# A change to a kernel

A Trainium2 kernel in raw Bass. Each change is traced through the code before it is run; then its result is given, and at the end why.

## The inputs

From the reference program:

~~~python
D_MODEL = 2048
BATCH = 1
SEQ = 256
DEPTH = 1
MLA_HEADS = 8
MLA_Q_RANK = 512
MLA_KV_RANK = 256
MLA_NOPE_DIM = 128
MLA_ROPE_DIM = 64
MLA_V_DIM = 128
MLA_QK_DIM = MLA_NOPE_DIM + MLA_ROPE_DIM
MLA_Q_BLOCK = 128
MOBA_HEADS = 8
MOBA_HEAD_DIM = 128
MOBA_BLOCK = 256
MOBA_TOPK = 3
MOBA_Q_CHUNK = 32
MLA_WIDTH = MLA_HEADS * MLA_V_DIM
MOBA_WIDTH = MOBA_HEADS * MOBA_HEAD_DIM
MIX_WIDTH = MLA_WIDTH + MOBA_WIDTH
IN_SPLITS = (MLA_Q_RANK, MLA_KV_RANK, MLA_ROPE_DIM, MOBA_WIDTH, MOBA_WIDTH, MOBA_WIDTH)
IN_PROJ_DIM = sum(IN_SPLITS)
FFN_DIM = 5632
ROPE_THETA = 10000.0
NORM_EPS = 1e-6
NEG_INF = -1e30
kernel_name = "hymba_mla_moba_macaron_block"
_drawn_inputs = setup_inputs
def setup_inputs(seed: int = 0) -> dict:
    key = jax.random.key(seed)
    ks = jax.random.split(key, 24)
    def w(k, fan_in, fan_out):
        return jax.random.normal(k, (DEPTH, fan_in, fan_out), jnp.float32) * fan_in ** -0.5
    def g(k, n):
        return 1.0 + 0.02 * jax.random.normal(k, (DEPTH, n), jnp.float32)
    return {
        "x": jax.random.normal(ks[0], (BATCH, SEQ, D_MODEL), jnp.float32),
        "ffn1_pre_g": g(ks[1], D_MODEL),
        "ffn1_w_gate": w(ks[2], D_MODEL, FFN_DIM),
        "ffn1_w_up": w(ks[3], D_MODEL, FFN_DIM),
        "ffn1_w_down": w(ks[4], FFN_DIM, D_MODEL),
        "ffn1_post_g": g(ks[5], D_MODEL),
        "mix_pre_g": g(ks[6], D_MODEL),
        "w_in": w(ks[7], D_MODEL, IN_PROJ_DIM),
        "mla_q_norm_g": g(ks[8], MLA_Q_RANK),
        "mla_kv_norm_g": g(ks[9], MLA_KV_RANK),
        "mla_w_uq": w(ks[10], MLA_Q_RANK, MLA_HEADS * MLA_QK_DIM),
        "mla_w_ukv": w(ks[11], MLA_KV_RANK, MLA_HEADS * (MLA_NOPE_DIM + MLA_V_DIM)),
        "mla_out_g": g(ks[12], MLA_WIDTH),
        "moba_out_g": g(ks[13], MOBA_WIDTH),
        "w_out": w(ks[14], MIX_WIDTH, D_MODEL),
        "mix_post_g": g(ks[15], D_MODEL),
        "ffn2_pre_g": g(ks[16], D_MODEL),
        "ffn2_w_gate": w(ks[17], D_MODEL, FFN_DIM),
        "ffn2_w_up": w(ks[18], D_MODEL, FFN_DIM),
        "ffn2_w_down": w(ks[19], FFN_DIM, D_MODEL),
        "ffn2_post_g": g(ks[20], D_MODEL),
    }
def setup_inputs(seed=0):
    import zlib
    import numpy as np
    out = dict(_drawn_inputs(seed))
    spreads = {}
    factors = {'ffn1_pre_g': 3.056,
     'ffn1_post_g': 4.423,
     'mla_q_norm_g': 6.387,
     'mla_kv_norm_g': 4.056,
     'mla_out_g': 22.667,
     'moba_out_g': 21.73,
     'mix_post_g': 10.629,
     'ffn2_pre_g': 19.875,
     'ffn2_post_g': 35.069}
    for name, (base, spread) in spreads.items():
        noise = np.random.default_rng([zlib.crc32(name.encode()), seed]).standard_normal(out[name].shape)
        drawn = base * np.exp(spread * noise) if base else spread * noise
        out[name] = __import__('jax').numpy.asarray(drawn.astype(out[name].dtype))
    for name, factor in factors.items():
        out[name] = (out[name] * factor).astype(out[name].dtype)
    return out
~~~

## The kernel

This version passes the check below. Parts that the changes do not touch are left out, as marked.

~~~python
from collections import namedtuple
from contextlib import ExitStack
import numpy as np
import concourse.bass as bass
from concourse import mybir
P = 128
TILES = 2
TOKENS = P * TILES
D = 2048
DC = D // P
FFN = 5632
FB = 256
N_FB = FFN // FB
FC = FFN // P
HEADS = 8
HD = 128
ROPE = 64
Q_RANK, KV_RANK = 512, 256
QC, KVC = Q_RANK // P, KV_RANK // P
BANK = 512
# ... lines 21 to 33 left out
IN_BLOCKS, UQ_BLOCKS, UKV_BLOCKS, OUT_BLOCKS = 8, 4, 4, 4
# ... lines 35 to 37 left out
DOWN1 = GU1 + 4 * N_FB
DP = 32
IN = DOWN1 + DP
UQ = IN + 4 * IN_BLOCKS
UKV = UQ + UQ_BLOCKS
OUT = UKV + UKV_BLOCKS
GU2 = OUT + 4 * OUT_BLOCKS
DOWN2 = GU2 + 4 * N_FB
# ... lines 46 to 57 left out
T_UQ = T_QK + 4
T_UKV = T_UQ + UQ_BLOCKS
T_GU2 = T_UKV + UKV_BLOCKS
K_GU1 = T_GU1
# ... lines 62 to 68 stand in the diff
ACT = mybir.ActivationFunctionType
F32 = mybir.dt.float32
F32R = mybir.dt.float32r
BF16 = mybir.dt.bfloat16
Piece = namedtuple("Piece", "index slot fills split")
PLAIN = 4
def fills_before(first):
    return first // RAW - (2 * (UNITS - 1) + DP // RAW) * (first >= IN)
def piece(first, i=0, step=0):
# ... lines 78 to 81 left out
def unit_behind(v):
    return unit_at(v.half + v.odd, 1 - v.odd)
def down_chunks(n):
    return 2 * D_CHUNKS + 2 * (n % HALF)
L1, L2, L3, L4 = range(PLAIN)
LAST_UNIT = unit_at((UNITS - 2) // 2, 1)
O_P3, O_P1, O_P7, O_P6, O_P2, O_P5, O_P4 = range(5, 12)
# ... lines 89 to 98 left out
D_GROUPS = 4
# ... lines 100 to 105 left out
def build_layer(nc, x, xT_in, stream, paired, gains, post_gains, rope, out):
    ctx = ExitStack()
    with ctx:
        def sb(name, shape, dt=F32, stack=ctx):
            return stack.enter_context(nc.sbuf_tensor(name, shape, dt))
        def sem(name):
            return ctx.enter_context(nc.semaphore(name))
# ... lines 113 to 150 left out
        with ExitStack() as s:
            hid_split = sb("hid_split", [P, 2, 2, 2, TOKENS], F32R, s)
# ... lines 153 to 156 left out
        with ExitStack() as s:
            sb("junk_at", [P, 2, 2, 2, TOKENS], F32, s)
            junk = sb("junk", [P, D], BF16, s)
# ... lines 160 to 170 left out
        with ExitStack() as s:
            scaled = sb("scaled", [P, TILES, D], F32, s)
# ... lines 173 to 181 left out
        gain_row = sb("gain_row", [P, D])
# ... lines 183 to 185 left out
        with ExitStack() as s:
            part1 = sb("part1", [P, TILES, BANK], F32, s)
            part0 = sb("part0", [P, TILES, BANK], F32, s)
        sumsq = sb("sumsq", [P, TILES, 4])
        var = sb("var", [P, 10, TILES])
# ... lines 191 to 201 left out
        banks = ctx.enter_context(nc.psum_tensor("banks", [P, 8, BANK], F32))
# ... lines 203 to 218 left out
        piece_used = sem("piece_used")
        tile0_done = sem("tile0_done")
        rows_ready = sem("rows_ready")
        quad_turned = sem("quad_turned")
        act_hi_ready = sem("act_hi_ready")
        act_ready = sem("act_ready")
        squared = sem("squared")
# ... lines 226 to 261 left out
        side_hi_ready = sem("side_hi_ready")
        side_ready = sem("side_ready")
        end_kept = sem("end_kept")
        end_step = sem("end_step")
# ... lines 266 to 271 stand in the diff
        last_var_ready = sem("last_var_ready")
        last_rs_ready = sem("last_rs_ready")
        scores_ready = sem("scores_ready")
        peaked = sem("peaked")
# ... lines 276 to 288 left out
        def tile_of(t):
            return slice(t * P, (t + 1) * P)
        def quarter(k):
            return slice(k * BANK, (k + 1) * BANK)
        def down_banks(half, t):
            return ((6, 0), (2, 4))[half][t]
# ... lines 295 to 336 left out
        def per_unit(stage, u, count, n):
            return u * count + (ffn(stage) * count * (UNITS - 1) - count + n)
# ... lines 339 to 383 left out
        def rs_of(job, t=TILES - 1):
# ... lines 385 to 387 left out
        def _(sp):
# ... lines 389 to 471 left out
            def load_down_stage(stage, gain_row_use):
# ... lines 473 to 477 left out
                for n in range(1, D_STEPS):
# ... lines 479 to 492 left out
                    last = group == D_GROUPS - 1
# ... lines 494 to 546 left out
            for t in range(TILES):
                for k in range(4):
                    sp.wait_ge(rows_ready, 24 + 4 * t + k + 1)
                    sp.dma_start(out_dram[:, t, quarter(k)], rows[:, t, quarter(k)]).then_inc(stored, 16)
            sp.wait_ge(stored, 16 * 4 * TILES)
        @block.gpsimd
        def _(pool):
# ... lines 554 to 562 left out
            steps, sums = [0], [0]
            def step(ins):
                ins.then_inc(var_ready, 1)
                steps[0] += 1
                pool.wait_ge(var_ready, steps[0])
            def inverse_rms(job, parts, width, factor, col=0):
                c = factor ** -2
                for n in range(parts):
                    for t in range(TILES):
                        sums[0] += 1
                        pool.wait_ge(squared, sums[0])
                        one = slice(t, t + 1)
                        if n == 0:
                            step(nc.gpsimd.tensor_scalar(var[:, job, one], sumsq[:, one, col], c / width, c * EPS,
                                                         ALU.mult, ALU.add))
# ... lines 578 to 583 stand in the diff
            def add_quads(stage, v):
                pool.wait_ge(sum_ready, per_unit(stage, v.u, 2, 1))
                nc.gpsimd.dma_start(quad_raw(R12), paired[bass.ds(quad_row(stage, v, R11), 1), :, :]
                                    .rearrange("o p n -> (o p) n"), accum_op=ALU.add).then_inc(sum1_landed, 16)
                pool.wait_ge(lo_ready, made(stage, v.u, O_P6))
                nc.gpsimd.dma_start(quad_raw(R11), paired[bass.ds(quad_row(stage, v, R21), 1), :, :]
                                    .rearrange("o p n -> (o p) n"), accum_op=ALU.add).then_inc(sum4_landed, 16)
# ... lines 591 to 616 left out
        def _(act):
# ... lines 618 to 633 left out
            def square(of, scratch, tile, col):
                if squares[0]:
                    act.wait_ge(squared, squares[0])
                nc.scalar.activation(scratch, of, ACT.Square, accum_out=sumsq[:, tile, col:col + 1])\
                  .then_inc(squared, 1)
                squares[0] += 1
            def gate(stage, b, parity):
                first, job = (B_GU1, R_PRE1) if stage == GU1 else (B_GU2, R_PRE2)
# ... lines 642 to 646 left out
            def plain_high(stage, v, k):
                if k == L1 and v.first:
                    free = stage + 7
                elif k == L1:
                    free = used(stage, v.u - 1, L3)
                elif k == L2 and v.first:
                    free = stage + 8
                elif k == L2:
                    free = used(stage, v.u - 1, L4)
                else:
                    free = used(stage, v.u, {L3: L1, L4: L2}[k])
                turn = plain_turn(v, k)
                act.wait_ge(plain_landed[turn], plain_fills(stage, v, k) * 16)
                act.wait_ge(piece_used, free)
                nc.scalar.activation(w_hi[:, turn, :], plain_raw(v, k), ACT.Copy).then_inc(hi_ready, 1)
            def operand_high(stage, v, op):
                if op in (O_P3, O_P1, O_P2):
                    q = OP_RAW[op]
                    act.wait_ge(pair_landed[q], v.u * 16 + 16 * ffn(stage) * QUAD_LOADS)
                if op == O_P3 and not v.first:
                    act.wait_ge(piece_used, used(stage, v.u - 1, O_P2))
                elif op == O_P1 and not v.first:
                    act.wait_ge(piece_used, used(stage, v.u - 1, O_P4))
                elif op == O_P7:
                    act.wait_ge(sum_ready, per_unit(stage, v.u, 2, 1))
                    act.wait_ge(op_used, per_unit(stage, v.u, 3, OP_COUNT[O_P1]))
                elif op == O_P6:
                    act.wait_ge(sum_ready, per_unit(stage, v.u, 2, 2))
                    act.wait_ge(op_used, per_unit(stage, v.u, 3, OP_COUNT[O_P3]))
                elif op == O_P5:
                    act.wait_ge(sum1_landed, per_unit(stage, v.u, 16, 16))
                    act.wait_ge(op_used, per_unit(stage, v.u, 3, OP_COUNT[O_P7]))
                elif op == O_P2:
                    act.wait_ge(piece_used, used(stage, v.u, O_P6))
                elif op == O_P4:
                    act.wait_ge(sum4_landed, per_unit(stage, v.u, 16, 16))
                    act.wait_ge(piece_used, used(stage, v.u, O_P5))
                nc.scalar.activation(op_hi[OP_SLOT[op]][:, :], op_raw(op), ACT.Copy)\
                  .then_inc(hi_ready if op in MADE else op_hi_ready, 1)
            def keep_part(stage, v, to, op):
                if op == O_P1 and not v.first:
                    act.wait_ge(taken, v.u * 4 + 2 * (B_GU1 if stage == GU1 else B_GU2))
                if op in USED:
                    act.wait_ge(piece_used, used(stage, v.u, op))
                else:
                    act.wait_ge(op_used, per_unit(stage, v.u, 3, OP_COUNT[op]))
                nc.scalar.copy(to, banks[:, OP_BANK[op], :]).then_inc(part_kept, 1)
# ... lines 694 to 698 left out
            def unit(stage, v, last=False):
                u = v.u
                if not v.first:
                    gate_mixed(stage, u * 2 - 1, part0, per_unit(stage, u - 1, 4, 3))
                operand_high(stage, v, O_P7)
                operand_high(stage, v, O_P6)
# ... lines 705 to 717 stand in the diff
                gate_mixed(stage, u * 2, part1, per_unit(stage, u, 4, 1))
                if not last:
                    operand_high(stage, unit_behind(v), O_P3)
                keep_hidden(stage, u * 2 + 1, u * 2)
                if not last:
                    operand_high(stage, unit_behind(v), O_P1)
            def keep_hidden(stage, b, order):
                first = T_GU1 if stage == GU1 else T_GU2
                act.wait_ge(turned, order + (first + 1))
                nc.scalar.copy(hidT[:, bass.ds(2 * b, 2), :],
                               banks[:, 4, :].rearrange("p (c n) -> p c n", c=2)).then_inc(kept, 1)
# ... lines 729 to 793 left out
            def down_operand_high(gu_stage, stage, n):
                group, op = down_group(n), D_ORDER[n % len(D_ORDER)]
                if n == 0:
                    act.wait_ge(piece_used, used(gu_stage, LAST_UNIT.u, O_P4))
# ... lines 798 to 801 left out
                else:
                    act.wait_ge(down_sum_ready, down_sum(stage, group, {O_P7: 1, O_P5: 2, O_P6: 3, O_P4: 4}[op]))
                nc.scalar.activation(op_split_at(0), down_raw(op), ACT.Copy).then_inc(down_hi_ready, 1)
            def side_high(stage, group, k):
                if group == 0:
                    act.wait_ge(piece_used, stage)
# ... lines 808 to 820 left out
            def square_down(stage, half):
                done = (half + 1) * HALF
                for t in range(TILES):
                    if t == 0:
                        act.wait_ge(tile0_done, done + (DP + OUT_BLOCKS if stage == DOWN2 else 0))
                    else:
# ... lines 827 to 832 stand in the diff
                act.wait_ge(plain_landed[pc.split], 16 * (pc.fills + 1))
                for j in range(2):
                    cols = slice(j * D // 2, (j + 1) * D // 2)
                    nc.scalar.activation(w_hi[:, pc.split, cols], raw[:, pc.slot, cols], ACT.Copy)                      .then_inc(last_hi_ready, 1)
# ... lines 837 to 844 left out
            def down_proj(gu_stage, stage):
                take_pair_down(stage, 0)
                down_operand_high(gu_stage, stage, 0)
                side_high(stage, 0, SIDE_A11)
                take_pair_down(stage, 1)
                side_high(stage, 0, SIDE_SUMS)
                gate_mixed(gu_stage, N_FB - 1, part0, per_unit(gu_stage, UNITS - 1, 4, 3))
                for n in range(1, D_STEPS + 1):
                    half, i = (n - 1) // D_HALF, (n - 1) % D_HALF
                    ahead = HALF * half + i + 2
                    pc = down_piece_of(stage, ahead)
                    last = stage == DOWN2 and ahead == DP - 1
                    if not last:
                        take_high_down(pc)
                    if n < D_STEPS:
                        down_operand_high(gu_stage, stage, n)
                    if not last:
                        hid_high_down(pc, ahead)
                    group, op = down_group(n), D_ORDER[n % len(D_ORDER)]
                    if n == 2:
                        keep_hidden(gu_stage, N_FB - 2, N_FB - 1)
                    if op == O_P1 and n < D_STEPS:
                        side_high(stage, group, SIDE_SUMS)
                    elif op == O_P3:
                        side_high(stage, group, SIDE_REST)
                    elif op == O_P7 and group % 2:
                        keep_end(stage, half)
                    elif op == O_P4 and group < D_GROUPS - 1:
                        side_high(stage, group + 1, SIDE_A11)
                    if n == D_HALF:
                        take_pair_down(stage, HALF)
                        square_down(stage, 0)
                        take_pair_down(stage, HALF + 1)
# ... lines 878 to 1004 left out
            def square_out(n):
                for t in range(TILES):
                    if t == 0:
                        act.wait_ge(tile0_done, DP + n + 1)
                    else:
                        act.wait_ge(piece_used, OUT + 4 * n + 4)
                    square(result(n, t), junk[:, 0:BANK], t, n)
            def mix_out():
# ... lines 1013 to 1022 left out
                take_high(piece(GU2))
                square_out(OUT_BLOCKS - 1)
                take_high(piece(GU2 + 1))
            act.dma_start(gain[:, :], gains).then_inc(gains_landed, 16)
# ... lines 1027 to 1033 stand in the diff
            attention()
            mix_out()
            gate_up(GU2, 3)
            down_proj(GU2, DOWN2)
            take_high_last(down_piece_of(DOWN2, DP - 1))
            square_last()
        @block.vector
        def _(dve):
            def take_low(pc, width=PIECE):
                dve.wait_ge(hi_ready, pc.index + 1)
                nc.vector.tensor_tensor(w_lo[:, pc.split, 0:width], raw[:, pc.slot, 0:width],
                                        w_hi[:, pc.split, 0:width], ALU.subtract).then_inc(lo_ready, 1)
            def turn_low(turn, k, chunks=range(4)):
                for j in chunks:
                    c = 4 * k + j
                    if turn == 0 and k == 0:
                        dve.wait_ge(act_hi_ready, j + 1)
                    elif j % 2 == 0:
                        dve.wait_ge(act_hi_ready, DC * turn + c + 2)
                    nc.vector.scalar_tensor_tensor(
                        out=act_split(turn, c)[1], in0=turned_chunk(turn, c),
                        scalar=gain[:, DC * turn + c:DC * turn + c + 1], in1=act_split(turn, c)[0], op0=ALU.mult, op1=ALU.subtract).then_inc(act_ready, 1)
            def multiply_hidden(stage, b, parity):
                turns, job, before = (T_GU1, R_PRE1, 0) if stage == GU1 else (T_GU2, R_PRE2, N_FB)
                if not (isinstance(b, int) and b == 0):
                    dve.wait_ge(turned, turns + b)
                for t in range(TILES):
                    dve.wait_ge(silu_ready, b * 2 + (2 * before + t + 1))
                    nc.vector.scalar_tensor_tensor(
                        out=hid[:, t, :], in0=result(parity, t)[:, FB:], scalar=rs[:, job, t:t + 1],
                        in1=silu[:, t, :], op0=ALU.mult, op1=ALU.mult).then_inc(taken, 1)
            def plain_low(stage, v, k):
                turn = plain_turn(v, k)
                dve.wait_ge(hi_ready, made(stage, v.u, k))
                nc.vector.tensor_tensor(w_lo[:, turn, :], plain_raw(v, k), w_hi[:, turn, :], ALU.subtract)\
                  .then_inc(lo_ready, 1)
            def operand_low(stage, v, op):
                if op in MADE:
                    dve.wait_ge(hi_ready, made(stage, v.u, op))
                else:
                    dve.wait_ge(op_hi_ready, per_unit(stage, v.u, 3, OP_COUNT[op]))
# ... lines 1075 to 1077 left out
            def sum3(stage, v):
                dve.wait_ge(pair_landed[R12], v.u * 16 + 16 * ffn(stage) * QUAD_LOADS)
                nc.vector.tensor_tensor(quad_raw(R22), quad_raw(R22), quad_raw(R12), ALU.add).then_inc(sum_ready, 1)
            def sum2(stage, v):
                dve.wait_ge(sum_ready, per_unit(stage, v.u, 2, 1))
                nc.vector.tensor_tensor(quad_raw(R11), quad_raw(R11), quad_raw(R22), ALU.add).then_inc(sum_ready, 1)
            def join_part(part, t, other, op=ALU.add):
                nc.vector.tensor_tensor(part[:, t, :], part[:, t, :], other, op).then_inc(parts_joined, 1)
            def mix_block(stage, u, part, bank, behind, joined, sign=ALU.add):
                job = R_PRE1 if stage == GU1 else R_PRE2
                dve.wait_ge(piece_used, used(stage, u, behind))
                dve.wait_ge(parts_joined, per_unit(stage, u, 4, joined))
                for t in range(TILES):
                    nc.vector.scalar_tensor_tensor(
                        out=part[:, t, :], in0=banks[:, bank + t, :], scalar=rs[:, job, t:t + 1],
                        in1=part[:, t, :], op0=ALU.mult, op1=sign).then_inc(block_mixed, 1)
            def multiply_mixed(stage, order, part, mixes):
                turns, before = (T_GU1, 0) if stage == GU1 else (T_GU2, N_FB)
                dve.wait_ge(turned, order + turns)
                for t in range(TILES):
                    dve.wait_ge(block_mixed, mixes + t)
                    dve.wait_ge(silu_ready, order * 2 + (2 * before + t + 1))
                    nc.vector.tensor_tensor(hid[:, t, :], part[:, t, FB:], silu[:, t, :], ALU.mult).then_inc(taken, 1)
            def unit(stage, v, last=False):
                u = v.u
                if not v.first:
                    mix_block(stage, u - 1, part0, 0, L4, 4)
                sum2(stage, v)
                if not v.first:
# ... lines 1107 to 1126 stand in the diff
                    operand_low(stage, unit_behind(v), O_P3)
                dve.wait_ge(piece_used, used(stage, u, O_P4))
                join_part(part0, 1, banks[:, Z_BANK, :])
                if not last:
                    operand_low(stage, unit_behind(v), O_P1)
                    sum3(stage, unit_behind(v))
            def spread_rs(stage):
                job = R_PRE1 if stage == GU1 else R_PRE2
# ... lines 1135 to 1143 left out
            def norm_pairs(stage):
                dve.wait_ge(rs_turned, ffn(stage) + 1)
                dve.wait_ge(norm_step, 5 * ffn(stage) + 1)
                for a in range(PAIRS):
                    both = normed[:, a, :, :].rearrange("p (k t) n -> p k (t n)", k=2)
                    row = banks[:, X_BANK, 0:TOKENS].unsqueeze(1).to_broadcast([P, 2, TOKENS])
                    ins = nc.vector.tensor_tensor(both, both, row, ALU.mult)
# ... lines 1151 to 1174 left out
            def add_residual(job, turn, scale_last, following=None):
                def add(k, t):
                    if k == 0:
                        scale_last(t)
                        dve.wait_ge(rows_landed[t], 16 * 2)
                        dve.wait_ge(rs_ready, rs_of(job, t))
                        dve.wait_ge(y_scaled, scaled_parts[job] - 1 + t)
                    nc.vector.scalar_tensor_tensor(
                        out=rows[:, t, quarter(k)], in0=scaled[:, t, quarter(k)], scalar=rs[:, job, t:t + 1],
                        in1=rows[:, t, quarter(k)], op0=ALU.mult, op1=ALU.add).then_inc(rows_ready, 1)
                for k in range(4):
                    for t in range(TILES):
                        add(k, t)
                    if k >= 1:
                        if k == 3:
                            take_low(piece(following + 2))
                        turn_low(turn, k - 1)
                    if k == 1:
                        take_low(piece(following + 1))
                take_low(piece(following + 3))
                turn_low(turn, 3)
# ... lines 1196 to 1205 left out
            def finish():
                def add_part(t, n):
# ... lines 1208 to 1210 left out
                    nc.vector.tensor_scalar(var[:, R_POST2, t:t + 1], sumsq[:, t, 1 + n:2 + n], 4.0 / D,
                                            var[:, R_POST2, t:t + 1], ALU.mult, ALU.add).then_inc(last_var_ready, 1)
                    nc.vector.tensor_tensor(scaled[:, t, quarter(2 + n)], banks[:, down_banks(1, t) + n, :],
                                            gain_row[:, quarter(2 + n)], ALU.mult).then_inc(y_scaled, 1)
                def add(t, k):
                    nc.vector.scalar_tensor_tensor(
                        out=rows[:, t, quarter(k)], in0=scaled[:, t, quarter(k)], scalar=rs[:, R_POST2, t:t + 1],
                        in1=rows[:, t, quarter(k)], op0=ALU.mult, op1=ALU.add).then_inc(rows_ready, 1)
                dve.wait_ge(var_ready, VAR_STEPS)
                for t in range(TILES):
# ... lines 1221 to 1223 left out
                    dve.wait_ge(y_scaled, 8 + 2 * OUT_BLOCKS + 2 * t)
# ... lines 1225 to 1227 left out
            def gate_up(stage):
# ... lines 1229 to 1241 left out
                split_pairs(stage)
                v = unit_at(0, 0)
                dve.wait_ge(pair_ready, ffn(stage) + 1)
# ... lines 1245 to 1251 stand in the diff
                    unit(stage, unit_at(i, 1))
                    unit(stage, unit_at(i + 1, 0))
                unit(stage, LAST_UNIT, True)
            def take_low_down(pc):
                dve.wait_ge(hi_ready, pc.index + 1)
                nc.vector.tensor_tensor(w_lo[:, pc.split, :], raw[:, pc.slot, :], w_hi[:, pc.split, :],
                                        ALU.subtract).then_inc(lo_ready, 1)
            def hid_low_down(stage, pc, n):
                dve.wait_ge(hid_hi_ready, DP * down(stage) + n + 1)
                c = down_chunks(n)
                nc.vector.tensor_tensor(hid_split[:, pc.split, 1], hidT[:, c:c + 2, :],
                                        hid_split[:, pc.split, 0], ALU.subtract).then_inc(hid_lo_ready, 1)
# ... lines 1264 to 1286 left out
            def sum_sides(stage, group):
                hid_at, to = hid_pairs(group), side_sums(group)
                step = 3 * (D_GROUPS * down(stage) + group)
# ... lines 1290 to 1298 left out
            def side_low(stage, group, k):
                dve.wait_ge(side_hi_ready, side(stage, group, k))
                if k == SIDE_SUMS:
                    ins = nc.vector.tensor_tensor(sums_lo[:, :, :, :], side_sums(group)[:, :, :, :],
                                                  sums_hi[:, :, :, :], ALU.subtract)
                else:
                    ins = nc.vector.tensor_tensor(side_of(side_lo, k), hid_side(group, k), side_of(side_hi, k),
                                                  ALU.subtract)
                ins.then_inc(side_ready, 1)
            def end_sum(stage, half, to, bank_of, other, step):
                dve.wait_ge(end_step, 4 * (2 * down(stage) + half) + step)
# ... lines 1310 to 1312 left out
            def end_add(bank, k):
                nc.vector.tensor_tensor(banks[:, bank, :], banks[:, bank, :], end_part(k), ALU.add).then_inc(end_added, 1)
            def tiles_before(stage):
                return DP + OUT_BLOCKS if stage == DOWN2 else 0
            def end_first(stage, half):
                dve.wait_ge(end_kept, 2 * down(stage) + half + 1)
                dve.wait_ge(tile0_done, tiles_before(stage) + HALF * half + 13)
                end_add(down_banks(half, 0), 1)
            def end_second(stage, half):
# ... lines 1322 to 1326 left out
                dve.wait_ge(tile0_done, tiles_before(stage) + HALF * half + 14)
                end_add(down_banks(half, 0) + 1, 4)
            def end_third(stage, half):
# ... lines 1330 to 1333 left out
                dve.wait_ge(piece_used, stage + HALF * half + 14)
                end_add(down_banks(half, 1) + 1, 7)
                dve.wait_ge(down_used, down_step(stage, D_HALF * half + 13))
                end_add(down_banks(half, 1), 3)
            def scale_down(half, sums_before, t):
                cols = slice(half * D // 2, (half + 1) * D // 2)
                dve.wait_ge(squared, sums_before + t + 1)
# ... lines 1341 to 1346 stand in the diff
                take_both_down(stage, 0)
                mix_block(gu_stage, UNITS - 1, part0, 0, L4, 4)
                down_operand_low(stage, 0)
                side_low(stage, 0, SIDE_A11)
                take_both_down(stage, 1)
                side_low(stage, 0, SIDE_SUMS)
                multiply_mixed(gu_stage, N_FB - 1, part0, per_unit(gu_stage, UNITS - 1, 4, 3))
                for n in range(1, D_STEPS + 1):
# ... lines 1355 to 1357 left out
                    last = stage == DOWN2 and ahead == DP - 1
# ... lines 1359 to 1570 left out
            def take_low_half(pc, half, first_half=None):
# ... lines 1572 to 1576 left out
                ins = nc.vector.tensor_tensor(w_lo[:, pc.split, cols], raw[:, pc.slot, cols],
# ... lines 1578 to 1608 left out
            def mix_out():
# ... lines 1610 to 1618 left out
                for n in range(1, OUT_BLOCKS):
                    take_low(piece(OUT + 4 * n))
                    take_low(piece(OUT + 4 * n + 1))
                    for t in range(TILES):
                        scale_out(n - 1, t)
                    take_low(piece(OUT + 4 * n + 2))
# ... lines 1625 to 1631 stand in the diff
                if j < 3:
                    dve.wait_ge(chunk_hi_ready, j + 1)
                else:
                    dve.wait_ge(hi_ready, 1)
                nc.vector.tensor_tensor(w_lo[:, 0, quarter(j)], raw[:, 0, quarter(j)], w_hi[:, 0, quarter(j)],
# ... lines 1637 to 1648 left out
            turn_low(0, 2)
            take_low(piece(GU1 + 3))
            turn_low(0, 3)
# ... lines 1652 to 1665 stand in the diff
            def three_passes(out_ap, hi, lo, rhs_hi, rhs_lo, start, stop, chain=False):
                nc.tensor.matmul(out_ap, hi, rhs_hi, start=start, stop=False, skip_group_check=chain)
                nc.tensor.matmul(out_ap, hi, rhs_lo, start=False, stop=False, skip_group_check=chain)
                return nc.tensor.matmul(out_ap, lo, rhs_hi, start=False, stop=stop, skip_group_check=chain)
            def turn(n_turn, k):
                source = heads if n_turn == 2 else rows
                if n_turn != 2 and k >= 2:
                    pe.wait_ge(act_ready, DC * n_turn + 4 * (k - 1))
                if n_turn == 2 and k == 1:
                    pe.wait_ge(peaked, 2 * HEADS)
                if n_turn == 2 and k == 3:
                    pe.wait_ge(act_ready, DC * n_turn + 8)
# ... lines 1678 to 1725 left out
            def plain_product(stage, v, k):
# ... lines 1727 to 1742 left out
                mm.then_inc(piece_used, 1)
            def product(stage, v, op):
# ... lines 1745 to 1747 left out
                else:
                    pe.wait_ge(op_lo_ready, per_unit(stage, u, 3, OP_COUNT[op]))
                if op == O_P3 and v.first:
                    pe.wait_ge(pair_ready, ffn(stage) + 1)
                elif op == O_P3:
                    pe.wait_ge(parts_joined, per_unit(stage, u - 1, 4, 3))
                elif op == O_P1 and not v.first:
                    pe.wait_ge(part_kept, per_unit(stage, u - 1, 4, 4))
                elif op == O_P7 and not v.first:
                    pe.wait_ge(parts_joined, per_unit(stage, u - 1, 4, 4))
                elif op == O_P6:
                    pe.wait_ge(part_kept, per_unit(stage, u, 4, 1))
                elif op == O_P5:
                    pe.wait_ge(part_kept, per_unit(stage, u, 4, 3))
                elif op == O_P2:
                    pe.wait_ge(parts_joined, per_unit(stage, u, 4, 2))
                elif op == O_P4:
                    pe.wait_ge(part_kept, per_unit(stage, u, 4, 2))
                slot = OP_SLOT[op]
                fresh = op in (O_P1, O_P3, O_P2, O_P7)
                for a in range(PAIRS):
                    hi, lo = pair_act(op, a)
                    mm = three_passes(banks[:, OP_BANK[op], :], hi, lo, op_hi[slot][:, quarter(a)],
                                      op_lo[:, slot, quarter(a)], start=fresh and a == 0, stop=a == PAIRS - 1,
                                      chain=True)
                mm.then_inc(piece_used if op in USED else op_used, 1)
            def unit(stage, v):
# ... lines 1775 to 1783 stand in the diff
                product(stage, v, O_P2)
                product(stage, v, O_P4)
                turn_hidden(stage, v.u * 2)
                plain_product(stage, v, L4)
# ... lines 1788 to 1793 left out
            def turn_hidden(stage, b):
                blocks, keeps = ((B_GU1, K_GU1) if stage == GU1 else (B_GU2, K_GU2))
                if not (isinstance(b, int) and b == 0):
                    pe.wait_ge(kept, b + keeps)
                pe.wait_ge(taken, b * 2 + (2 * blocks + 2))
                for c in range(2):
                    for t in range(TILES):
                        mm = nc.tensor.transpose(banks[:, 4, c * TOKENS + t * P:c * TOKENS + (t + 1) * P],
                                                 hid[:, t, tile_of(c)], ident[:, :])
                mm.then_inc(turned, 1)
# ... lines 1804 to 1817 left out
            def down_piece(stage, n, mixes=None):
                pc, half = down_piece_of(stage, n), n // HALF
                added = 4 * (2 * down(stage) + half)
                pe.wait_ge(hid_lo_ready, DP * down(stage) + n + 1)
                pe.wait_ge(lo_ready, pc.index + 1)
                rhs_hi, rhs_lo = cut(w_hi, pc.split, 2, D // 2), cut(w_lo, pc.split, 2, D // 2)
                for t in range(TILES):
                    b = down_banks(half, t)
                    if t and mixes is not None:
                        pe.wait_ge(block_mixed, mixes)
                    if n % HALF == 13 and t == 0:
# ... lines 1829 to 1834 stand in the diff
                        for lhs, rhs in ((hi, rhs_hi), (hi, rhs_lo), (lo, rhs_hi)):
                            for k in range(2):
                                mm = nc.tensor.matmul(banks[:, b + k, :], lhs, rhs[:, j, quarter(k)],
                                                      start=n % HALF == 0 and j == 0 and lhs is hi and rhs is rhs_hi,
                                                      stop=True, skip_group_check=True)
                    mm.then_inc(piece_used if t else tile0_done, 1)
            def down_product(gu_stage, stage, n):
# ... lines 1842 to 1846 left out
                if fresh and half and op in (O_P1, O_P5):
                    pe.wait_ge(y_scaled, (4 + 2 * OUT_BLOCKS if stage == DOWN2 else 0) + (1 if op == O_P1 else 2))
                if fresh and not half and op == O_P6:
                    pe.wait_ge(kept, (K_GU1 if gu_stage == GU1 else K_GU2) + N_FB)
                for a in range(D_PAIRS):
                    hi, lo = side_act(op, a)
# ... lines 1853 to 1855 left out
            def down_proj(gu_stage, stage):
                mixed = per_unit(gu_stage, UNITS - 1, 4, 4)
                pe.wait_ge(parts_joined, mixed)
                for half in range(2):
                    down_piece(stage, HALF * half, None if half else mixed)
                    for i in range(D_HALF):
                        down_product(gu_stage, stage, D_HALF * half + i)
                        n = HALF * half + i + 1
                        if not (stage == DOWN2 and n == DP - 2):
                            down_piece(stage, n)
                        if half == 0 and i == 0:
                            turn_hidden(gu_stage, N_FB - 1)
                    if not (stage == DOWN2 and half):
                        down_piece(stage, HALF * half + HALF - 1)
                if stage == DOWN2:
                    last_pieces(down_piece_of(stage, DP - 2), down_piece_of(stage, DP - 1))
            def last_pieces(before, last):
                def passes(pc, t, n, j):
                    rhs_hi, rhs_lo = cut(w_hi, pc.split, 2, D // 2), cut(w_lo, pc.split, 2, D // 2)
                    hi = hid_split[:, pc.split, 0, j, tile_of(t)]
                    lo = hid_split[:, pc.split, 1, j, tile_of(t)]
# ... lines 1877 to 1964 left out
            def latent_up():
                width = 2 * (HD + ROPE)
# ... lines 1967 to 2034 left out
            def out_piece(pc, i, n, n_turn=None):
                pe.wait_ge(lo_ready, pc.index + 1)
                rhs_hi, rhs_lo = cut(w_hi, pc.split, 4, BANK), cut(w_lo, pc.split, 4, BANK)
                def chunk(j, t):
                    c = 4 * i + j
                    hi, lo = act_split(2, c)
                    return three_passes(result(n, t), hi[:, tile_of(t)], lo[:, tile_of(t)],
                                        rhs_hi[:, j, :], rhs_lo[:, j, :], start=(c == 0), stop=(c == DC - 1))
                if i < 3:
                    for j in range(4):
                        if n_turn is not None:
                            pe.wait_ge(act_ready, DC * n_turn + 4 * i + j + 1)
                        for t in range(TILES):
                            mm = chunk(j, t)
                    mm.then_inc(piece_used, 1)
                else:
                    if n_turn is not None:
                        pe.wait_ge(act_ready, DC * (n_turn + 1))
                    for t in range(TILES):
                        for j in range(4):
                            mm = chunk(j, t)
                        mm.then_inc(piece_used if t else tile0_done, 1)
            def mix_out():
                pe.wait_ge(act_ready, 2 * DC + 4)
                out_piece(piece(OUT), 0, 0)
                turn(2, 2)
                out_piece(piece(OUT + 1), 1, 0, 2)
                turn(2, 3)
                for i in range(2, 4):
                    out_piece(piece(OUT + i), i, 0, 2)
# ... lines 2065 to 2071 stand in the diff
            for _ in range(WARM):
                nc.tensor.matmul(banks[:, 5, 0:P], mask[:, 0:P], mask[:, 0:P], start=True, stop=True)
            pe.wait_ge(consts_made, 1)
            gate_up(GU1, 0)
            down_proj(GU1, DOWN1)
# ... lines 2077 to 2082 left out
def rope_tables():
    parts = []
# ... lines 2085 to 2088 left out
    return np.concatenate(parts, axis=1).astype(np.float32)
def lay_out_weights(w):
    stream = np.zeros((PIECES, P, PIECE), np.float32)
    paired = np.zeros((8 * (UNITS - 1) + 8 * D_GROUPS, P, OPERAND), np.float32)
    def put(first, a):
        groups, cols, chunks, _, width = a.shape
# ... lines 2095 to 2101 left out
        both = np.concatenate([gate, up], axis=4)
# ... lines 2103 to 2157 left out
~~~

## The check

Each version is built for the chip and then run in the instruction-level simulator with its race detector on. The run must end, and the outputs must be finite and agree with the reference within bounds. A version can fail by a data race, a semaphore race, a deadlock, NaN or inf, wrong values, a read of memory that it has not written, or a refusal by the build. The simulator fills memory that was never written with NaN and refuses most reads of bytes that still belong to an earlier tile. The race detector takes semaphore waits and drains, with what follows from them, as order. Queue order serves between TensorE's matmuls and transposes, except in the row-tile case below; on another engine it does not order a compute instruction's write after an earlier compute instruction's read, whatever the distance. It also counts as data races, when nothing orders them, two engines on one PSUM bank and 32-partition quadrant, reads included; two matmuls from different row tiles of one tiling mode into one bank and quadrant; and two Pool instructions in which different Q7 cores both read or both write the same 16 partitions, the cores being counted from each operand's start partition. A wait on an engine's compute instruction covers its earlier compute instructions. Most reads of SBUF or PSUM bytes last written under another tensor's name are refused, padding included.

## Change 1, to the kernel above

~~~diff
--- before.py
+++ after.py
@@ -62,7 +62,7 @@
 K_QK, K_UQ, K_UKV, K_GU2 = T_QK - 1, T_UQ - 1, T_UKV - 1, T_GU2 - 1
 G_Q, G_KV = 4 * DC, 4 * DC + QC
 G_ROWS = 4 * DC + QC + KVC
-VAR_STEPS, LAST_SUMS = 2 * (1 + 2 + 1 + 1 + 1 + 1 + 1 + OUT_BLOCKS + 1 + 1), 28
+VAR_STEPS, LAST_SUMS = 1 + 2 * (1 + 2 + 1 + 1 + 1 + 1 + 1 + OUT_BLOCKS + 1 + 1), 29
 MOBA_TAB, MLA_TAB = 3 * HD // 2, 3 * ROPE // 2
 (R_PRE1, R_POST1, R_PRE_MIX, R_Q, R_KV, R_MOBA, R_MLA, R_POST_MIX, R_PRE2, R_POST2) = range(10)
 ALU = mybir.AluOpType
@@ -266,6 +266,7 @@
         end_added = sem("end_added")
         y_scaled = sem("y_scaled")
         last_bank_done = sem("last_bank_done")
+        near_bank_done = sem("near_bank_done")
         last_hid_ready = sem("last_hid_ready")
         last_hi_ready = sem("last_hi_ready")
         last_lo_ready = sem("last_lo_ready")
@@ -578,6 +579,11 @@
                         else:
                             step(nc.gpsimd.tensor_scalar(var[:, job, one], sumsq[:, one, n], c / width,
                                                          var[:, job, one], ALU.mult, ALU.add))
+                        if job == R_POST1 and n == parts - 1 and t == TILES - 1:
+                            sums[0] += 1
+                            pool.wait_ge(squared, sums[0])
+                            step(nc.gpsimd.tensor_scalar(var[:, job, one], sumsq[:, one, parts], c / width,
+                                                         var[:, job, one], ALU.mult, ALU.add))
                         if n == parts - 1 and job != R_POST2:
                             nc.gpsimd.tensor_tensor(rs[:, job, one], var[:, job, one], minus_half[:, one], ALU.pow)\
                               .then_inc(rs_ready, 1)
@@ -705,13 +711,22 @@
                 plain_high(stage, v, L2)
                 keep_part(stage, v, part0[:, 0, :], O_P1)
                 plain_high(stage, v, L3)
-                keep_hidden(stage, 1 if v.first else u * 2 - 2, u * 2 - 1)
-                keep_part(stage, v, part1[:, 1, :], O_P7)
-                operand_high(stage, v, O_P5)
+                if v.first:
+                    keep_part(stage, v, part1[:, 1, :], O_P7)
+                    operand_high(stage, v, O_P5)
+                    keep_hidden(stage, 1, 1)
+                else:
+                    keep_hidden(stage, u * 2 - 2, u * 2 - 1)
+                    keep_part(stage, v, part1[:, 1, :], O_P7)
+                    operand_high(stage, v, O_P5)
                 keep_part(stage, v, part0[:, 1, :], O_P6)
                 operand_high(stage, v, O_P2)
-                plain_high(stage, v, L4)
-                keep_part(stage, v, part1[:, 0, :], O_P5)
+                if v.first:
+                    keep_part(stage, v, part1[:, 0, :], O_P5)
+                    plain_high(stage, v, L4)
+                else:
+                    plain_high(stage, v, L4)
+                    keep_part(stage, v, part1[:, 0, :], O_P5)
                 operand_high(stage, v, O_P4)
                 if not last:
                     plain_high(stage, unit_behind(v), L1)
@@ -827,6 +842,14 @@
                         act.wait_ge(piece_used, stage + done)
                     b = down_banks(half, t)
                     square(banks[:, b:b + 2, :].rearrange("p b n -> p (b n)"), junk[:, 0:D // 2], t, half)
+            def square_end(stage):
+                act.wait_ge(tile0_done, DP)
+                b = down_banks(1, 0)
+                square(banks[:, b:b + 2, :].rearrange("p b n -> p (b n)"), junk[:, 0:D // 2], 0, 1)
+                act.wait_ge(near_bank_done, 1)
+                square(banks[:, down_banks(1, 1), :], junk[:, 0:BANK], 1, 1)
+                act.wait_ge(piece_used, stage + DP)
+                square(banks[:, down_banks(1, 1) + 1, :], junk[:, 0:BANK], 1, 2)
             def take_high_last(pc):
                 act.wait_ge(piece_used, pc.index - 1)
                 nc.scalar.copy(hid_split[:, pc.split, 0], hidT[:, FC - 2:FC, :]).then_inc(last_hid_ready, 1)
@@ -1027,7 +1050,7 @@
             gate_up(GU1, 0)
             down_proj(GU1, DOWN1)
             take_high(piece(IN))
-            square_down(DOWN1, 1)
+            square_end(DOWN1)
             take_high(piece(IN + 1))
             mix_in()
             latent_up()
@@ -1107,20 +1130,29 @@
                     multiply_mixed(stage, u * 2 - 1, part0, per_unit(stage, u - 1, 4, 3))
                 operand_low(stage, v, O_P7)
                 operand_low(stage, v, O_P6)
+                if v.first:
+                    multiply_hidden(stage, 1, 1)
                 plain_low(stage, v, L2)
                 plain_low(stage, v, L3)
                 operand_low(stage, v, O_P5)
                 operand_low(stage, v, O_P2)
-                plain_low(stage, v, L4)
+                if not v.first:
+                    plain_low(stage, v, L4)
                 dve.wait_ge(part_kept, per_unit(stage, u, 4, 4))
                 join_part(part1, 1, part1[:, 0, :])
                 dve.wait_ge(op_used, per_unit(stage, u, 3, OP_COUNT[O_P3]))
                 join_part(part1, 0, banks[:, Y_BANK, :], ALU.subtract)
+                if v.first:
+                    plain_low(stage, v, L4)
                 operand_low(stage, v, O_P4)
                 mix_block(stage, u, part1, 2, L2, 2, ALU.subtract)
-                if not last:
+                if v.first:
+                    multiply_mixed(stage, u * 2, part1, per_unit(stage, u, 4, 1))
                     plain_low(stage, unit_behind(v), L1)
-                multiply_mixed(stage, u * 2, part1, per_unit(stage, u, 4, 1))
+                else:
+                    if not last:
+                        plain_low(stage, unit_behind(v), L1)
+                    multiply_mixed(stage, u * 2, part1, per_unit(stage, u, 4, 1))
                 dve.wait_ge(piece_used, used(stage, u, O_P2))
                 join_part(part0, 0, banks[:, Y_BANK, :])
                 if not last:
@@ -1245,7 +1277,6 @@
                 operand_low(stage, v, O_P3)
                 operand_low(stage, v, O_P1)
                 plain_low(stage, v, L1)
-                multiply_hidden(stage, 1, 1)
                 sum3(stage, v)
                 unit(stage, v)
                 with dve.Fori(0, (UNITS - 3) // 2) as i:
@@ -1341,6 +1372,11 @@
                 b = down_banks(half, t)
                 nc.vector.tensor_tensor(scaled[:, t, cols], banks[:, b:b + 2, :].rearrange("p b n -> p (b n)"),
                                         gain_row[:, cols], ALU.mult).then_inc(y_scaled, 1)
+            def scale_last_half(t):
+                dve.wait_ge(squared, 4 + 2 * t + 1)
+                b = down_banks(1, t)
+                nc.vector.tensor_tensor(scaled[:, t, D // 2:], banks[:, b:b + 2, :].rearrange("p b n -> p (b n)"),
+                                        gain_row[:, D // 2:], ALU.mult).then_inc(y_scaled, 1)
             def down_proj(gu_stage, stage, sums_before, gain_loads):
                 dve.wait_ge(piece_used, used(gu_stage, LAST_UNIT.u, O_P5))
                 sum_sides(stage, 0)
@@ -1625,7 +1661,7 @@
                     take_low(piece(OUT + 4 * n + 3))
                 take_low(piece(GU2))
             def scale_out(n, t):
-                dve.wait_ge(squared, 16 + 2 * n + t + 1)
+                dve.wait_ge(squared, 17 + 2 * n + t + 1)
                 nc.vector.tensor_tensor(scaled[:, t, quarter(n)], result(n, t), gain_row[:, quarter(n)],
                                         ALU.mult).then_inc(y_scaled, 1)
             for j in range(4):
@@ -1652,14 +1688,14 @@
             gate_up(GU1)
             down_proj(GU1, DOWN1, 2, 1)
             take_low(piece(IN))
-            add_residual(R_POST1, 1, lambda t: scale_down(1, 4, t), IN)
+            add_residual(R_POST1, 1, scale_last_half, IN)
             mix_in()
             latent_up()
             attention()
             mix_out()
             add_residual(R_POST_MIX, 3, lambda t: scale_out(OUT_BLOCKS - 1, t), GU2)
             gate_up(GU2)
-            down_proj(GU2, DOWN2, 26, 3)
+            down_proj(GU2, DOWN2, 27, 3)
             finish()
         @block.tensor
         def _(pe):
@@ -1775,9 +1811,12 @@
                 product(stage, v, O_P3)
                 product(stage, v, O_P1)
                 plain_product(stage, v, L1)
-                turn_hidden(stage, v.u * 2 - 1)
+                if not v.first:
+                    turn_hidden(stage, v.u * 2 - 1)
                 product(stage, v, O_P7)
                 product(stage, v, O_P6)
+                if v.first:
+                    turn_hidden(stage, v.u * 2 - 1)
                 plain_product(stage, v, L2)
                 product(stage, v, O_P5)
                 plain_product(stage, v, L3)
@@ -1829,6 +1868,16 @@
                         pe.wait_ge(end_added, added + 1)
                     if n % HALF == 14:
                         pe.wait_ge(end_added, added + (4 if t else 2))
+                    if stage == DOWN1 and n == DP - 1 and t:
+                        for k in range(2):
+                            for j in range(2):
+                                hi = hid_split[:, pc.split, 0, j, tile_of(t)]
+                                lo = hid_split[:, pc.split, 1, j, tile_of(t)]
+                                for lhs, rhs in ((hi, rhs_hi), (hi, rhs_lo), (lo, rhs_hi)):
+                                    mm = nc.tensor.matmul(banks[:, b + k, :], lhs, rhs[:, j, quarter(k)],
+                                                          start=False, stop=True, skip_group_check=True)
+                            mm.then_inc(piece_used if k else near_bank_done, 1)
+                        continue
                     for j in range(2):
                         hi = hid_split[:, pc.split, 0, j, tile_of(t)]
                         lo = hid_split[:, pc.split, 1, j, tile_of(t)]
@@ -2065,7 +2114,7 @@
                 for n in range(1, OUT_BLOCKS):
                     for i in range(4):
                         if i == 0 and n >= 2:
-                            pe.wait_ge(squared, 16 + 2 * (n - 1))
+                            pe.wait_ge(squared, 17 + 2 * (n - 1))
                             pe.wait_ge(y_scaled, 4 + 2 * (n - 1))
                         out_piece(piece(OUT + 4 * n + i), i, n)
             pe.wait_ge(mask_cleared, 1)
~~~

### Trace

1. The hunks in diff order:
- `VAR_STEPS` 28 -> 29 and `LAST_SUMS` 28 -> 29.
- New semaphore `near_bank_done`.
- Pool `inverse_rms`: extra step for `R_POST1`, tile 1, reading `sumsq[:, 1, parts]`.
- ACT `unit`: in the first unit `keep_hidden` moves behind `keep_part(O_P7)` and `operand_high(O_P5)`; `keep_part(O_P5)` moves ahead of `plain_high(L4)`.
- ACT `square_end`: three squares, banks 2-3, 4, 5; it replaces `square_down(DOWN1, 1)`.
- DVE `unit`: first unit takes in `multiply_hidden(stage, 1, 1)`, delays L4's low part, and swaps `multiply_mixed` with the next L1.
- DVE `gate_up` loses its `multiply_hidden`.
- DVE `scale_last_half`; `scale_out` base 17; DOWN2 base 27.
- PE `unit`: first turn moves behind P6.
- PE `down_piece`: the last DOWN1 piece, tile 1, goes bank by bank.
- PE `mix_out` base 17.

2. Do the square counts agree? PRE1 gives 2. POST1 half 0 gives 3, 4; `square_end` gives 5 (tile 0, col 1), 6 (tile 1, bank 4, col 1), 7 (tile 1, bank 5, col 2). PRE_MIX ends at 9, Q and KV at 13, MOBA and MLA at 17, the eight OUT squares at 25, PRE2 at 27, POST2's first half at 29. This matches 17 in both `mix_out` places, 27 for `down_proj(GU2, ...)`, and `LAST_SUMS` 29. Any absolute wait on `squared` inside the left-out `mix_in` or attention lines cannot be checked here.

3. Pool for POST1: n=0 waits 3, 4; n=1 waits 5, 6; then the new branch waits 7. `parts` is 2, so it reads column 2 of tile 1, exactly where square 7 puts its sum. `step` waits `var_ready` after each add, so `var[:, job, one]` is complete before the `pow`. The `rs_ready` count stays one per tile. `VAR_STEPS`: 2 * 14 + 1 = 29, and the one extra `step` is the only addition.

4. Is `sumsq` col 2 safe, given that `part1` and `part0` are allocated in a stack closed just before `sumsq`, so the addresses may coincide? The read takes bytes written by square 7 under the name `sumsq`. That square follows `piece_used` at `stage + DP`, long after `multiply_mixed(..., part0, ...)`. The later writers of column 2, the OUT squares among them, stand behind rows that needed this `rs`. Closed.

5. PE last piece, n = 31, t = 1, b = 4. Tile 0 takes the old loop and makes `tile0_done` 32. Tile 1 then issues k=0: six matmuls on bank 4, `near_bank_done` 1; k=1: six on bank 5, `piece_used` + 1. `continue` skips the common increment, so `piece_used` still gains exactly one. `start=False` fits, since n % 16 is 15 and the groups have been open since piece 16. The same 12 products are summed. The `end_added` waits were met at n = 30.

6. Does ACT collide with PE? Square 5 reads banks 2-3 after `tile0_done` 32, while PE writes 4 and 5. Square 6 reads bank 4 after `near_bank_done`, while PE writes 5. Square 7 waits for `piece_used`. The Trainium skill's PSUM page places conflicts per bank and quadrant, so bank 4 beside bank 5 is clean. `square` waits on the previous `squared` before reusing `junk`.

7. DVE: `scale_last_half` waits 4 + 0 + 1 = 5 for tile 0 and 4 + 2 + 1 = 7 for tile 1. At 5, ACT is on banks 4-5 and DVE reads 2-3. At 7, both of tile 1's banks are finished by PE and ACT. `junk` may overlap `scaled`; the tile-1 write waits for the last square, and the tile-0 write waits for 5 as before. Squares 6 and 7 write only the first 512 junk elements, a subset of the old 1024. Each tile gives one `y_scaled`.

8. First unit (u = 1, since `per_unit` subtracts `count`), counter order. ACT `hi_ready`: P6, L2, L3, P5, P2, L4, P4, next L1, as before. `part_kept`: P1, P7, P6, P5, as before. DVE `lo_ready`: P6, L2, L3, P5, P2, L4, P4, next L1. `taken`: block 1 then 2. `turned` and `kept` keep their order as well.

9. Deadlock in that unit? P7's high part needs `sum_ready` 1 and P1's product; P6's needs `sum_ready` 2 and P3's product. PE issues P3 and P1 first, and `sum3`, `sum2` now precede `multiply_hidden` on DVE. DVE therefore reaches `multiply_hidden` without needing L1 or the turn. Its inputs are block 0 turned and block 1's silu. ACT must have issued that silu before the unit, because formerly P7's high part depended on `sum3` behind `multiply_hidden`. If the left-out lines of `plain_product` hold L1 for `taken`, that wait is still met.

10. Continuing: PE runs P7, P6 (`part_kept` 1), then turn(1), which needs `kept` for block 0 and `taken` for block 1. ACT `keep_part(O_P7)` and P5's high part need only P7's product and the Pool DMA, both ahead. `keep_hidden(1)` then meets turn(1). P5 on PE needs `part_kept` 3, which ACT gives after it. `keep_part(O_P5)` needs P5, issued before L3 and L4, so delaying L4's high part forms no cycle. P2 needs `parts_joined` 2, and those joins now come before DVE waits for L4. P4 follows once L4's and P4's highs and lows are made.

11. `multiply_mixed(2)` before next L1's low part: it needs turn(1), the mix behind L2, and silu from ACT's `gate_mixed`. ACT first makes the next L1's high part, which needs L3 used, not DVE's low part. PE turn(2) then needs `taken` and `kept` for block 1, both available. No cycle.

12. Was the old early wait on `taken` protecting anything? Unless L1, ahead of them on PE, waits for `taken`, P7 and P6 may now run beside `multiply_hidden`, which reads `result(1, t)`, `rs` and `silu` and writes `hid`. P6 accumulates in P1's bank and P7 has P4's bank, as the waits and `fresh` show, while the L1/L2 products fill banks 2-3. L1 stood ahead of turn(1) before and the low part of L1 ahead of `multiply_hidden`, so its guard cannot have been the moved wait. ACT's write of `part0` may also overlap it in time; `rs`, `silu` and `hid` are live together with the parts in every later unit, so they share no bytes. Bank 4 is rewritten only after `kept`.

13. The forecast is a pass. The riskiest new access is square 6 reading bank 4 while PE fills bank 5, closed by `act.wait_ge(near_bank_done, 1)`; next is DVE's tile-1 read, closed by the wait for 7. The residual risk is a stale `squared` number or an L1 guard in left-out lines.

Verdict before the run: it passes the check (chance of passing: 86 in 100).

### Result

The version passed the check. It also gave the right result on a Trainium2 chip.

## Why change 1 passed

A near version failed with a data race:

~~~text
PsumBankConflict: PSUM bank conflict (core 0): Activation READ(banks) and the earlier DVE READ(banks) both use PSUM bank 2, partitions 0-31, and nothing orders them: the earlier instruction is DVE instruction #452 and engine Activation is only synchronized with DVE instructions through #450.
Prior Instruction I-3964 : DVE TensorTensor wait:S[tile0_done]>=32 out=[dt.float32@scaled_set+1024:[[4096, 128], [1, 1024]]] in=[dt.float32@banks_set+1024:[[4096, 128], [1, 1024]], dt.float32@gain_row_set+1024:[[2048, 128], [1, 1024]]] op=AluOpType.mult  update:S[y_scaled]++1
[cut]
~~~

From that version to this one (the hunks that bear on the fault; 5 others are left out):

~~~diff
--- before.py
+++ after.py
@@ -1357,8 +1374,5 @@
                                         gain_row[:, cols], ALU.mult).then_inc(y_scaled, 1)
             def scale_last_half(t):
-                if t == 0:
-                    dve.wait_ge(tile0_done, DP)
-                else:
-                    dve.wait_ge(piece_used, DOWN1 + DP)
+                dve.wait_ge(squared, 4 + 2 * t + 1)
                 b = down_banks(1, t)
                 nc.vector.tensor_tensor(scaled[:, t, D // 2:], banks[:, b:b + 2, :].rearrange("p b n -> p (b n)"),
~~~

The easiest break is two engines reading one PSUM bank. After piece 31, `square_end` waits `tile0_done` for `DP`, 32, and ACT reads banks 2-3. DVE must read the same banks to form `scaled`. `scale_last_half` begins with `dve.wait_ge(squared, 4 + 2 * t + 1)`: 5 for tile 0, 7 for tile 1. Square 5 is ACT's read of banks 2-3, and 7 is its last read of tile 1, bank 5, so DVE starts only after ACT has finished.

The near version waited `tile0_done` 32 or `piece_used` at `DOWN1 + DP` instead, the very counts `square_end` waits for. Those waits order both readers behind PE and not behind each other. The message's DVE instruction I-3964 waits `tile0_done` >= 32 and reads `banks` from element 1024, which is 1024 / 512 = bank 2. The Activation side is not named; likely it is tile 0's square. Tile 1 had the same gap on bank 5; the message does not reach it.

The check's text and the message give the rule that reads count. The Trainium skill's PSUM page agrees for the chip: a ScalarE read with a VectorE read on one bank and quadrant raised the collision error on every execute. The near version on a chip: not run. The kernel before the change was protected by `dve.wait_ge(squared, sums_before + t + 1)` in `scale_down`.

The trace in hindsight. The forecast was right. Step 7 decided it: it paired the waits 5 and 7 with ACT's squares on banks 2-3 and 4-5. Steps 2 and 3 recount correctly: 7 squares up to POST1, 17 before the OUT squares, 29 after POST2's first half, and 2 * 14 + 1 = 29 steps. One statement in step 11 is false: `turn_hidden(stage, 2)` waits for `taken` at `b * 2 + (2 * blocks + 2)`, which is block 2's count, not block 1's; only its `kept` wait is for block 1. The step's conclusion holds, since `multiply_mixed` for block 2 needs turn(1) and not turn(2). Step 2 left open the absolute `squared` waits in left-out lines, step 7 the addresses of `junk` and `scaled`, and step 12 the banks behind `result(1, t)` and the guard in `plain_product`; the pass settles these for the simulator, and the right result on the chip is a separate run that agrees.

To carry over. When a wait on a consumer's counter is exchanged for one on the producer's, check whether another engine waits for the same producer count and reads the same PSUM bank, since two reads also need an order between them.
